# A change to a kernel

A Trainium2 kernel in raw Bass. Each change is traced through the code before it is run; then its result is given, and at the end why.

## The inputs

From the reference program:

~~~python
D_MODEL = 2048
BATCH = 1
SEQ = 256
DEPTH = 2
N_EVEN = (DEPTH + 1) // 2
N_ODD = DEPTH // 2
N_MEM = 256
ROPE_THETA = 500000.0
ROT_FRAC = 4
EPS = 1e-6
Q_BLOCK = 128
MLA_HEADS = 8
MLA_Q_RANK = 512
MLA_KV_RANK = 256
MLA_NOPE = 128
MLA_ROPE = 64
MLA_V = 128
MOBA_HEADS = 8
MOBA_DH = 128
MOBA_BLOCK = 256
MOBA_TOPK = 3
MOBA_QCHUNK = 32
SWA_HEADS = 16
SWA_KV_HEADS = 2
SWA_DH = 64
SWA_WINDOW = 128
DIL_HEADS = 6
DIL_DH = 128
DIL_PATTERNS = ((128, 1), (512, 4), (2048, 16))
MEM_HEADS = 4
MEM_DH = 128
MEMQ_W = MEM_HEADS * MEM_DH
EVEN_VW = MLA_HEADS * MLA_V + MOBA_HEADS * MOBA_DH + MEMQ_W
EVEN_SPLITS = (MLA_Q_RANK, MLA_KV_RANK, MLA_ROPE, 3 * MOBA_HEADS * MOBA_DH, MEMQ_W, EVEN_VW)
EVEN_IN = sum(EVEN_SPLITS)
ODD_VW = SWA_HEADS * SWA_DH + DIL_HEADS * DIL_DH + MEMQ_W
ODD_SPLITS = ((SWA_HEADS + 2 * SWA_KV_HEADS) * SWA_DH, 3 * DIL_HEADS * DIL_DH, MEMQ_W, ODD_VW)
ODD_IN = sum(ODD_SPLITS)
GRID_W = 64
CTX_LEN = 256
N_MIXERS = 2
N_LRU = (DEPTH + 1) // 2
def setup_inputs(seed=0):
    out = dict(first_inputs(seed))
    for name, value in second_inputs(seed + 1).items():
        if name != "x":
            out[name + "_2"] = value
    return out
def setup_inputs(seed=0):
    import zlib
    import numpy as np
    out = dict(_drawn_inputs(seed))
    spreads = {}
    factors = {'ev_norm_g': 8.0,
     'ev_q_norm_g': 8.0,
     'ev_kv_norm_g': 8.0,
     'ev_mem_norm_g': 8.0,
     'od_norm_g': 8.0,
     'od_sinks': 33.362,
     'od_mem_norm_g': 8.0,
     'final_norm_g': 2.807,
     'lru_conv_b_2': 3.117,
     'lru_gate_b_2': 25.695,
     'att_q_norm_2': 8.0,
     'att_k_norm_2': 8.0,
     'att_lambda_2': 6.981,
     'att_subln_2': 4.822}
    for name, (base, spread) in spreads.items():
        noise = np.random.default_rng([zlib.crc32(name.encode()), seed]).standard_normal(out[name].shape)
        drawn = base * np.exp(spread * noise) if base else spread * noise
        out[name] = __import__('jax').numpy.asarray(drawn.astype(out[name].dtype))
    for name, factor in factors.items():
        out[name] = (out[name] * factor).astype(out[name].dtype)
    return out
~~~

## The kernel

This version passes the check below. Parts that the changes do not touch are left out, as marked.

~~~python
import math
from contextlib import ExitStack
import numpy as np
import concourse.bass as bass
from concourse import mybir
F32 = mybir.dt.float32
F32R = mybir.dt.float32r
ACT = mybir.ActivationFunctionType
ALU = mybir.AluOpType
AX = mybir.AxisListType.X
P = 128
SEQ = 256
D = 2048
KT = D // P
TT = SEQ // P
EPS = 1e-6
NEG = -1e30
MLA_HEADS, MLA_QR, MLA_KVR, NOPE, ROPE, MLA_DV = 8, 512, 256, 128, 64, 128
# ... lines 19 to 22 left out
EV_CKV = MLA_QR
EV_KPE = EV_CKV + MLA_KVR
EV_LAT = EV_KPE + ROPE
EV_QKV = 0
EV_QM = EV_QKV + 3 * MOBA_HEADS * DH
EV_GATE = EV_QM + MEMW
EV_W = EV_GATE + EV_VW
# ... lines 30 to 38 left out
OD_GATE = OD_QM + MEMW
OD_VW = SWA_HEADS * SWA_DH + DIL_HEADS * DH + MEMW
OD_IN = OD_GATE + OD_VW
EV_QA = EV_QKV
EV_KVA = EV_QA + MLA_HEADS * (NOPE + ROPE)
# ... lines 44 to 47 left out
CHUNK = 512
SLOTS = 8
HIS = 4
UNIT = 2 * CHUNK
# ... lines 52 to 126 left out
MOBA = Heads("moba", "plain", EV_QKV, EV_QKV + 1024, EV_QKV + 2048, EV_GATE + EV_Y_B * P, EV_Y_B, "causal", SC128)
MLA = Heads("mla", "mla", EV_QA, EV_KVA, EV_KVA + NOPE, EV_GATE, 0, "causal", (NOPE + ROPE) ** -0.5)
SWA = [Heads(f"swa{j}", "swa", 512 * j, j, OD_VC + 64 * j, OD_GATE + 512 * j, 4 * j, "swa", SC64, sink=8 * j) for j in range(2)]
# ... lines 130 to 137 stand in the diff
        self.even = heads in (MEM_EV, MOBA, MLA)
MOD_UNITS = iter(range(8 * N_MOD))
def with_mod(units, pairs):
# ... lines 141 to 144 left out
    for k in range(n + 1):
        for _ in range(places.count(k)):
            out += [("mod", next(MOD_UNITS)), ("mod", next(MOD_UNITS))]
        out += units[k:k + 1]
    return out
def lay_turns(first, plan, units):
    turns, at = [], 0
    for j, (heads, i, counts, pairs) in enumerate(plan):
        gaps = []
# ... lines 154 to 177 left out
OD_TURNS = lay_turns(10, [(SWA[j], i, (1, 3, 2, 1), (0, 1, 1, 1)) for j in range(2) for i in range(4)]
# ... lines 179 to 182 left out
RING = []
# ... lines 184 to 214 left out
POS = {unit: at for at, unit in enumerate(RING)}
assert len(POS) == len(RING)
UNIT0 = {stage: POS[stage, 0] for stage in ("od_out", "lru_in", "lru_out", "att_in", "att_out")}
LO_BY = []
# ... lines 219 to 230 left out
SPLIT_UNITS = [U for U, by in enumerate(LO_BY) if by is not None]
# ... lines 232 to 246 left out
    return max(POS[stage, u] for u in range(c * units_of(stage), (c + 1) * units_of(stage))) + 1
# ... lines 248 to 251 left out
EVICTED = ([(stage, c) for stage in ("mkv0", "mkv1", "ev_a") for c in range(2)] + [("ev_b", c) for c in EV_PRE + EV_FILL]
           + [("uq", c) for c in range(3)] + [("ukv", c) for c in range(4)] + [("ev_b", 8)] + [("od_b", c) for c in OD_PRE + (8,) + OD_FILL] + [("od_c", 0)])
BANKS = {}
_turned = 0
for _g, _chunk in enumerate(EVICTED):
    if _g < 6:
        BANKS[_chunk] = (2 * (_g % 2), 2 * (_g % 2) + 1)
    elif _chunk == ("od_b", OD_PRE[0]):
        BANKS[_chunk] = (2, 7)
        _turned = 0
    else:
# ... lines 263 to 272 stand in the diff
    g = EVICTED.index((stage, c))
    held = [2 * e + w + 1 for e in range(g) for w in range(2) if BANKS[EVICTED[e]][w] == BANKS[stage, c][m]]
    return max(held) if held else 0
def rows_free(bank, before):
    return max(2 * e + w + 1 for e in range(EVICTED.index(before)) for w in range(2) if BANKS[EVICTED[e]][w] == bank)
# ... lines 278 to 286 left out
def value_chunk(turn):
# ... lines 288 to 290 left out
    if h is MLA:
        return "ukv", i
    return ("ev_b", 4 + i // 2) if h is MOBA else ("od_b", 6 if h is DIL else 2)
ROPES = ("kpe", "moba0", "moba1", "mla", "swa0", "swa1", "dil")
def roped(name):
    return ROPES.index(name) + 1
YT = [("ev", p, 4 + j % 4) for j, p in enumerate((8, 9))] + [("ev", p, 2 + p % 2) for p in (4, 5, 6, 7)] + [("ev", p, 6 + p % 2) for p in range(4)] \
# ... lines 298 to 304 stand in the diff
CTX_BEHIND = {27: (4,), 29: (5,), 31: (6,), 32: (7,), 33: (2,), 34: (0,), 35: (1, 3)}
def build(nc, t, consts, out):
    ctx = ExitStack()
    with ctx:
        def sb(name, shape, dtype=F32, owner=ctx):
            return owner.enter_context(nc.sbuf_tensor(name, shape, dtype))
        def sem(name):
            return ctx.enter_context(nc.semaphore(name))
        PS = ctx.enter_context(nc.psum_tensor("ps", [P, 8, CHUNK], F32))
        X = sb("x_res", [P, TT, D])
# ... lines 315 to 321 stand in the diff
        HS = sb("head_stats", [P, 2, 16])
        SC = sb("scalars", [P, 512])
        with ExitStack() as as_landed:
            RA = sb("ring", [P, SLOTS, UNIT], owner=as_landed)
        WL = sb("ring_lo", [P, SLOTS, UNIT], F32R)
        WH = sb("ring_hi", [P, HIS, UNIT], F32R)
        with ExitStack() as first:
            MKVB = sb("mem_kv", [P, 2 * TT * 2 * MEMW], owner=first)
            with ExitStack() as start:
                MEMB = sb("mem_rows", [P, TT * D], owner=start)
# ... lines 332 to 334 left out
            HB = sb("proj", [P, 12800], owner=first)
# ... lines 336 to 342 left out
        def raw(U, n=UNIT):
            return RA[:, U % SLOTS, 0:n]
        def high(U, n=UNIT):
            return WH[:, SPLIT_BEFORE[U] % HIS, 0:n]
        def low(U, n=UNIT):
# ... lines 348 to 363 left out
        ident = const("ident")
        SUBG, QG, KG, SINK = BC[:, 0:128], BC[:, 128:192], BC[:, 192:256], BC[:, 256:272]
        MKV = MKVB[:].rearrange("p (l t c) -> p l t c", l=2, t=TT)
        HE = HB[:, 0:TT * EV_W].rearrange("p (t c) -> p t c", c=EV_W)
        HO = HB[:, 0:TT * OD_IN].rearrange("p (t c) -> p t c", c=OD_IN)
        MEMX = MEMB[:].rearrange("p (t d) -> p t d", t=TT)
        GR = GRB[:].rearrange("p (v c) -> p v c", c=P)
        HQ = AR[:, 0:TT * EV_LAT].rearrange("p (t c) -> p t c", c=EV_LAT)
# ... lines 372 to 383 left out
        MODS_EV, MODS_OD = HB[:, TT * EV_W:TT * EV_W + CHUNK], a_qrt
# ... lines 385 to 395 left out
        LA = LAF.rearrange("p (d s) -> p d s", d=2)
        LW = LWF.rearrange("p (d s) -> p d s", d=2)
        LTAB = SC[:, 164:164 + 18 * 12].rearrange("p (k j) -> p k j", j=12)
# ... lines 399 to 404 stand in the diff
        G_LAT, G_CTX, G_ATT = BUF[:, 12288:14336], BUF[:, 14336:16384], BUF[:, 0:D]
        TMP_G = G_LAT.rearrange("p (j c) -> p j c", j=4)
        ONES = BUF[:, 17408:17536]
# ... lines 408 to 419 left out
        GACC = d_y[:, 3 * 1024:3 * 1024 + CHUNK]
        DSQ = BUF[:, 13312:16384]
        DT1, DT2 = d_qkt[:, 0:512], d_qkt[:, 512:1024]
        DS48, DS8 = SC[:, 0:48], SC[:, 48:56]
        DYH, DYL = FTH[:, :, 0:SEQ], FTL[:, :, 0:SEQ]
        s_mem = [sem(f"mem_landed{q}") for q in range(4)]
        s_first_rows = sem("first_vector_rows_loaded")
        s_const, s_consta, s_rows, s_x, s_bc, s_ctx, s_fg, s_cx2, s_out = map(sem, (
            "const_loaded", "first_const_loaded", "vector_rows_loaded", "x_loaded", "bcast_loaded",
# ... lines 429 to 435 stand in the diff
        s_rope, s_kpe, s_kpt = map(sem, ("rope_done", "kpe_transposed", "kpe_ready"))
        s_kd, s_kdt, s_kts, s_t1, s_qk, s_sc, s_sm, s_mx, s_ex, s_pt, s_pe, s_o, s_rl, s_ys, s_yt, s_yh, s_ye = map(sem, (
            "swa_keys_doubled", "swa_keys_transposed", "swa_keys_ready", "head_qk_transposed", "head_qk_ready", "head_scores",
            "head_masked", "head_max", "head_exp", "head_p_transposed", "head_p_ready", "head_out", "head_recip", "head_y",
            "y_pair_transposed", "y_pair_hi", "y_pair_lo"))
        s_sk, s_sk2, s_l2 = map(sem, ("sink_shifted", "sink_max", "sink_added"))
        s_mods, s_modt, s_modd, s_msc = map(sem, ("mod_rows_ready", "mod_summed", "mod_ready", "mod_scale_ready"))
        s_gm, s_gsum = map(sem, ("gate_mod_step", "gate_summed"))
        s_dve = sem("vector_step")
        s_lam, s_exl, s_ltab, s_xg, s_xn0, s_xn1 = map(sem, (
            "lru_decay_ready", "lru_exp_ready", "lru_table_ready", "x_times_final_g", "rows0_chunk_normalized", "rows1_chunk_normalized"))
        SQUARED = np.cumsum([2, 2, 4, 2, 2]).tolist()
        s_gw = [sem(f"gate_weights_landed{b}") for b in range(2)]
        s_ri = sem("last_gates_taken")
        s_cv, s_xc, s_gt, s_sg, s_gs, s_ab, s_w2a, s_w2, s_sqr, s_ix, s_b, s_sn, s_hsum, s_y, s_bv = map(sem, (
            "lru_conv_tap", "lru_conv", "lru_gates", "lru_sigmoids", "lru_silu", "lru_a", "lru_a2", "lru_1ma2", "lru_sqrt",
            "lru_ix", "lru_b", "lru_scan", "lru_sum", "lru_y", "lru_block_vectors"))
        s_yhi, s_ylo = map(sem, ("y_hi", "y_lo"))
        s_dg, s_gb, s_gbe = map(sem, ("gate_diag", "gate_bcast", "gate_bcast_ready"))
        s_dqe, s_dstep, s_tstep, s_pstep, s_dm, s_dp0, s_qn = map(sem, (
            "diff_chunk_evicted", "diff_head_step", "diff_tail_step", "diff_prep_step", "diff_qk_ms", "diff_qk_root", "diff_qk_normal"))
        s_e1, s_e2, s_e3, s_e4, s_e5, s_e8, s_e9, s_e10, s_e11, s_oe = map(sem, (
            "diff_qk_transposed", "diff_qk_ready", "diff_scores", "diff_max", "diff_exp", "diff_weights",
            "diff_w_transposed", "diff_w_ready", "diff_o", "diff_o_ready"))
        s_om, s_or, s_oy, s_dyt, s_dye = map(sem, ("diff_o_ms", "diff_o_root", "diff_y", "diff_y_transposed", "diff_y_ready"))
        s_osq = sem("diff_o_square")
# ... lines 462 to 469 left out
        def landed(U, i=None, per=0):
            return at(16 * (U // SLOTS + 1), i, 16 * per // SLOTS)
        def lo_made(U, i=None, per=0, turns=0):
# ... lines 473 to 475 left out
        def raw_free(U, i=None, per=0, turns=0):
            return s_wused, at(U + 1 - turns * per, i, per)
        @block.sync
        def _(sp):
            sp.dma_start(CST[:], consts[:, 0:NCONST_ALL]).then_inc(s_const, 16)
            def unit(U, w, k0, nk, col, n, i=None, per=0):
                dst = raw(U, nk * n).rearrange("p (k n) -> p k n", k=nk)
                cols = col if i is None else sp.snap(col)
# ... lines 484 to 494 left out
            def weights(U, stage, u):
                c, j = divmod(u, units_of(stage))
                if stage == "mod":
                    layer, chunk = MOD_CHUNK[c]
# ... lines 499 to 508 left out
            for U, (stage, u) in enumerate(RING[:FIRST_LOOPED]):
# ... lines 510 to 523 left out
                if U == 9:
                    sp.dma_start(SUBG, t["att_subln_2"][0].unsqueeze(0).to_broadcast([P, 128])).then_inc(s_bc, 16)
                    sp.dma_start(QG, t["att_q_norm_2"][0].unsqueeze(0).to_broadcast([P, 64])).then_inc(s_bc, 16)
                    sp.dma_start(KG, t["att_k_norm_2"][0].unsqueeze(0).to_broadcast([P, 64])).then_inc(s_bc, 16)
                    sp.dma_start(LV, t["att_lambda_2"][0].rearrange("a b -> (a b)").unsqueeze(0).to_broadcast([P, 256])).then_inc(s_bc, 16)
                    sp.dma_start(SINK, t["od_sinks"][0].unsqueeze(0).to_broadcast([P, 16])).then_inc(s_bc, 16)
# ... lines 530 to 574 left out
            for c in range(4):
                cols = slice(c * CHUNK, (c + 1) * CHUNK)
                if c < 3:
                    sp.wait_ge(s_re, RES0["att_out"] + c + 1)
                    sp.dma_start(ov[:, :, cols], X[:, :, cols]).then_inc(s_out, 16)
                else:
                    for tt in range(TT):
                        sp.wait_ge(s_re, RES0["att_out"] + 4 + tt)
                        sp.dma_start(ov[:, tt, cols], X[:, tt, cols]).then_inc(s_out, 16)
            sp.wait_ge(s_out, 80)
        @block.tensor
        def _(pe):
            def split_ready(U, i=None, per=0):
                pe.wait_ge(*lo_made(U, i, per))
            def multiply(U, k0, nk, kt, n, tiles, x, i=None, per=0, hold=None, order=None, tile_done=None):
# ... lines 590 to 595 left out
                for m, bank in tiles:
                    if hold is not None and m in hold:
                        pe.wait_ge(*hold[m])
# ... lines 599 to 604 left out
                mm.then_inc(s_wused, used_by(U))
# ... lines 606 to 609 left out
            def xt(k, m):
                cols = slice(k * SEQ + m * P, k * SEQ + (m + 1) * P)
                return ATH[:, cols], ATL[:, cols]
            def project(stage, u, x=xt):
                c, j = divmod(u, units_of(stage))
                hold = {m: (s_ge, bank_free(stage, c, m)) for m in range(TT) if bank_free(stage, c, m)} if j == 0 else None
# ... lines 616 to 622 left out
            def out_of_even(u):
                c, j = divmod(u, 10)
                banks = ((0, 1), (4, 5), (2, 6), (0, 1))[c]
                hold = {8: {m: (s_ge, evicted("ev_b", 8)) for m in range(TT)}, 20: {m: (s_ye, 10) for m in range(TT)},
                        30: {m: (s_re, RES0["ev_out"] + 1) for m in range(TT)}}.get(u)
                pe.wait_ge(s_ye, YT_AT["ev", j] + 1)
# ... lines 629 to 631 left out
            def to_features(rows, first=0, count=8, before=None):
                for j in range(first, first + count):
# ... lines 634 to 638 left out
                    for k in range(2):
                        for tt in range(TT):
                            col = (k * TT + tt) * P
                            mm = pe.transpose(PS[:, 4 + q % 4, col:col + P], rows(tt, 2 * j + k), ident)
                    mm.then_inc(s_xt, 1)
                    fills[0] += 1
            def tiles_of(rows):
                return lambda tt, k: rows[:, tt, k * P:(k + 1) * P]
            def features_ready(ahead=0):
                pe.wait_ge(s_xl, fills[0] - ahead)
# ... lines 649 to 670 stand in the diff
                bank = YT[j][2]
                H, gate = (HE, EV_GATE) if layer == "ev" else (HO, OD_GATE)
                before = [e for e in range(j) if YT[e][2] == bank]
                if before:
                    pe.wait_ge(s_ye, before[-1] + 1)
                for k in range(2):
                    for tt in range(TT):
                        c = gate + (2 * p + k) * P
                        mm = pe.transpose(PS[:, bank, (k * TT + tt) * P:(k * TT + tt + 1) * P], H[:, tt, c:c + P], ident)
# ... lines 680 to 690 left out
            def head_turn(turn):
                h, i, n0 = turn.heads, turn.i, 2 * turn.number
                H = HE if turn.even else HO
# ... lines 694 to 700 left out
                if h is MLA:
                    pe.wait_ge(s_ge, evicted("ukv", i))
                for a in range(1 if h.pair else 2):
# ... lines 704 to 706 left out
                    if not h.pair:
                        for tt in range(TT):
                            k = h.k + (2 * i + a) * kv_width
                            rows = H[:, tt, k:k + P] if h.mem is None else MKV[:, h.mem, tt, k:k + P]
# ... lines 711 to 753 left out
                for a in range(2):
                    pe.wait_ge(s_pe, n0 + a + 1)
                    v = h.v if h.pair else h.v + (2 * i + a) * kv_width
                    for tt in range(TT):
                        kts = [kt for kt, t_ in h.blocks if t_ == tt]
                        for kt in kts:
                            rows = H[:, kt, v:v + w] if h.mem is None else MKV[:, h.mem, kt, v:v + w]
                            mm = pe.matmul(PS[:, 6 + a, tt * P:tt * P + w], PT[:, a, h.p_at(kt, tt):h.p_at(kt, tt) + P], rows,
                                           start=(kt == 0), stop=(kt == kts[-1]))
                    mm.then_inc(s_o, 1)
                if turn is OD_TURNS[-1]:
                    y_transposes_of("od", 1)
                    y_transposes_of("od", 2)
# ... lines 767 to 773 stand in the diff
            pe.wait_ge(s_first_rows, 16 * len(VECTORS[0]))
            pe.transpose(PS[:, 2, 0:VEC_ROWS[0]], GR[0:VEC_ROWS[0], 0, :], ident[0:VEC_ROWS[0], 0:VEC_ROWS[0]]).then_inc(s_vt, 1)
            def mem0(k, m):
                return xt(k, m)
            def mem1(k, m):
                cols = slice(k * SEQ + m * P, k * SEQ + (m + 1) * P)
                return M1H[:, cols], M1L[:, cols]
# ... lines 781 to 783 left out
            for u in range(8):
# ... lines 785 to 787 left out
                if u == 4:
# ... lines 789 to 791 left out
                    mm.then_inc(s_vt, 1)
            pe.wait_ge(s_vec, 4)
# ... lines 794 to 804 left out
            project_chunk("ev_a", 0)
            project_chunk("ev_a", 1)
            project_chunk("ev_b", 6)
# ... lines 808 to 814 stand in the diff
            for tt in range(TT):
                mm = pe.transpose(PS[0:ROPE, 7, tt * P:(tt + 1) * P], HQ[:, tt, EV_KPE:EV_KPE + ROPE], ident)
            mm.then_inc(s_kpe, 1)
# ... lines 818 to 823 left out
            fill([("ukv", 0)])
# ... lines 825 to 828 left out
            pe.wait_ge(s_ye, 2)
# ... lines 830 to 838 left out
            pe.wait_ge(s_ye, 6)
            fill(OUT_MID)
            assert fills[0] == FEATURES_OD
            def x_added(c):
                return lambda j: pe.wait_ge(s_re, RES0["ev_out"] + c + 1)
# ... lines 844 to 850 left out
            pe.wait_ge(s_re, RES0["ev_out"] + 3)
# ... lines 852 to 864 left out
            for j in range(2):
                for tt in range(TT):
                    mm = pe.transpose(PS[:, 5, (j * TT + tt) * P:(j * TT + tt + 1) * P], KD[:, j, tt, :], ident)
            mm.then_inc(s_kdt, 1)
            for turn in OD_TURNS:
                head_turn(turn)
            def od_out(u):
                c, j = divmod(u, 9)
                hold = None
# ... lines 874 to 880 stand in the diff
                od_out(p)
                for q in (range(3, 5), range(5, 7), range(7, 9))[p] if p < 3 else ():
                    if q == 3:
# ... lines 884 to 887 left out
            for u in range(9, 27):
                od_out(u)
# ... lines 890 to 895 left out
            def lru_first(part, half, lat):
                U = UNIT0["lru_in"] + part * 2 + half
                split_ready(U)
                if not lat:
                    pe.wait_ge(s_xl, FEATURES_CTX + (4 if half else 8))
                    if part == 0:
                        pe.wait_ge(s_re, RES0["od_out"] + 3)
                    else:
                        pe.wait_ge(s_re, RES0["od_out"] + 4)
# ... lines 905 to 912 left out
                if lat:
                    mm.then_inc(s_wused, 1)
# ... lines 915 to 939 left out
            def lru_products(b, i=None):
                n = lambda plus: at(b + plus, i, 2)
                pe.wait_ge(s_xc, n(1))
                for part in range(2):
                    if part:
                        pe.wait_ge(s_gs, n(1))
                    for half in range(2):
# ... lines 947 to 954 left out
                        mm.then_inc(s_wused, 1)
# ... lines 956 to 977 left out
            for u in range(8):
# ... lines 979 to 982 left out
                multiply(UNIT0["lru_out"] + u, 2 * u, 2, KT, CHUNK, all_tiles(0), lru_y,
                         hold={m: (s_ri, m + 1) for m in range(4)} if u == 0 else None)
            for j in range(6, 8):
                gate_row(j, j % 4, j - 3)
            for u in range(8):
                multiply(UNIT0["lru_out"] + 8 + u, 2 * u, 2, KT, CHUNK, all_tiles(1), ft,
                         hold={m: (s_gbe, 5 + m) for m in range(4)} if u == 0 else None)
            pe.wait_ge(s_re, RES0["lru_out"] + 1)
            product("lru_out", 2, KT, CHUNK, all_tiles(2), ft)
            pe.wait_ge(s_re, RES0["lru_out"] + 2)
            product("lru_out", 3, KT, CHUNK, [(2, 2), (3, 3)], ft)
            lat = fills[0]
            def lat_normal(j):
                pe.wait_ge(s_re, RES0["lru_out"] + 3)
# ... lines 997 to 1004 left out
            def att_unit(i, u):
                part, v = divmod(u, 8)
                hold = None
# ... lines 1008 to 1012 left out
                elif part == 1:
                    tiles = [(m, m) for m in range(4)]
                    if v == 0:
                        hold = {0: (s_re, RES0["att_out"]) if first else (s_dqe, i * 4 + 4), 2: (s_dqe, i * 4 + 5)}
                elif part == 2:
                    tiles = [(m, 4 + m) for m in range(4)]
                    if v == 0 and not first:
                        hold = {0: (s_e5, i * 8 + 8), 2: (s_e10, i * 8 + 8), 3: (s_oe, i * 8 + 8)}
# ... lines 1021 to 1067 left out
            def y_transposes(i, bank):
                pe.wait_ge(s_oy, i + 1)
                for j in range(4):
                    for tt in range(TT):
                        col = (j % 2 * TT + tt) * P
                        mm = pe.transpose(PS[:, bank + j // 2, col:col + P], OS[:, tt, j * P:(j + 1) * P], ident)
                mm.then_inc(s_dyt, 1)
# ... lines 1075 to 1081 stand in the diff
                    att_unit(i, u)
                if heads:
                    pe.wait_ge(s_dqe, i * 4 + 6)
# ... lines 1085 to 1094 left out
            for u in range(8):
                if u == 0:
                    pe.wait_ge(s_re, RES0["att_out"] - 1)
# ... lines 1098 to 1158 left out
            for j in range(2 * OUT_AHEAD - 1, len(OUT_UNITS)):
                c, u = OUT_UNITS[j]
                if c >= 2 and u == 0:
                    pe.wait_ge(s_re, RES0["att_out"] + c - 1)
                out_unit(j)
        @block.scalar
        def _(act):
            row = 0
            for name, layer, n in VECTORS[0]:
                act.dma_start(GR[row:row + n, 0, :], t[name][layer].rearrange("(r c) -> r c", c=P)).then_inc(s_first_rows, 16)
                row += n
            def hi(U, n=UNIT, i=None, per=0):
                act.wait_ge(s_w[U % SLOTS], landed(U, i, per))
                if SPLIT_BEFORE[U] >= HIS:
                    act.wait_ge(s_wused, at(SPLIT_UNITS[SPLIT_BEFORE[U] - HIS] + 1, i, per))
                act.copy(high(U, n), raw(U, n)).then_inc(s_hi, 1)
# ... lines 1175 to 1190 left out
            sums = [0]
            def chunk_squares(tiles, sums_of, c, junk):
                for tt in range(TT):
                    if sums[0]:
                        act.wait_ge(s_sqc, sums[0])
# ... lines 1196 to 1212 left out
            def evict(stage, c):
                act.wait_ge(s_gd, EVICTED.index((stage, c)) + 1)
                r, j0, n, silu = {"mkv0": 0, "mkv1": 0, "ev_a": 1, "ev_b": 1, "uq": 2, "ukv": 2, "od_b": 3, "od_c": 3}[stage], 0, CHUNK, False
                cols = slice(c * CHUNK, (c + 1) * CHUNK)
                if stage in ("mkv0", "mkv1"):
                    rows = MKV[:, 0 if stage == "mkv0" else 1]
                elif stage == "ev_a":
                    rows, cols, n = HQ, slice(EV_CKV, EV_LAT) if c else slice(0, MLA_QR), EV_LAT - EV_CKV if c else MLA_QR
                elif stage == "ev_b":
                    rows, silu = HE, c >= EV_GATE // CHUNK
                elif stage == "uq":
                    rows, cols = HE, slice(EV_QA + c * CHUNK, EV_QA + (c + 1) * CHUNK)
                elif stage == "ukv":
                    rows, j0, cols = HE, 2, slice(EV_KVA + c * CHUNK, EV_KVA + (c + 1) * CHUNK)
                elif stage == "od_b":
                    rows, silu = HO, c >= OD_GATE // CHUNK
                else:
                    rows, silu, n, cols = HO, True, OD_IN % CHUNK, slice(OD_IN // CHUNK * CHUNK, OD_IN)
                if stage in ("uq", "od_b"):
                    act.wait_ge(s_rs, r + 1)
                for m in range(TT):
                    if m:
                        act.wait_ge(s_wused, multiplied(stage, c))
# ... lines 1236 to 1243 left out
            def y_hi_of(layer, p):
                j = YT_AT[layer, p]
                act.wait_ge(s_yt, j + 1)
                act.copy(ATH[:, 2 * p * SEQ:(2 * p + 2) * SEQ], PS[:, YT[j][2], :]).then_inc(s_yh, 1)
# ... lines 1248 to 1282 left out
            act.wait_ge(s_vec, 1)
# ... lines 1284 to 1300 left out
            for u in range(8, 16):
# ... lines 1302 to 1304 left out
                if u == 13:
                    act.wait_ge(s_cond, 1)
                    act.wait_ge(s_vec, 4)
                    act.activation(CS[:, 0:2 * KT].rearrange("p (k v) -> p k v", v=2), GT[:, VEC_AT["c_2"]:VEC_AT["c_2"] + 32].rearrange("p (v k) -> p k v", v=2), ACT.Silu).then_inc(s_cs, 1)
                if u == 15:
                    act.wait_ge(s_lam, 1)
                    act.activation(SC[:, 0:32], SC[:, 0:32], ACT.Exp, scale=-1.0)
                    act.activation(SC[:, 64:66], SC[:, 64:66], ACT.Exp).then_inc(s_exl, 1)
# ... lines 1313 to 1414 left out
            def rows1_normalized(c):
                cols = slice(c * CHUNK, (c + 1) * CHUNK)
# ... lines 1417 to 1477 left out
            def gate_rows_out(dest, j, bank):
                act.wait_ge(s_gb, j + 1)
                act.copy(dest[:, j % 4 * CHUNK:(j % 4 + 1) * CHUNK], PS[:, bank, :]).then_inc(s_gbe, 1)
# ... lines 1481 to 1489 left out
            def lru_squares(c):
                act.wait_ge(s_re, RES0["lru_out"] + c + 1)
# ... lines 1492 to 1499 left out
            act.wait_ge(s_re, RES0["lru_out"] + 4)
# ... lines 1501 to 1511 left out
            act.wait_ge(s_re, RES0["lru_out"] + 5)
# ... lines 1513 to 1518 left out
            def take_chunk(i, part, dest, tiles, bank, silu=False):
                if isinstance(i, int):
                    act.wait_ge(s_wused, att_at(i - silu, 8 * part + 7) + 1)
                else:
                    act.wait_ge(s_wused, i * ATT_RING + (att_at(i, 8 * part + 7) + 1 - (ATT_RING if silu else 0)))
# ... lines 1524 to 1633 left out
        def _(dve):
            steps = [0]
            def link(ins):
                steps[0] += 1
                ins.then_inc(s_dve, 1)
                dve.wait_ge(s_dve, steps[0])
# ... lines 1640 to 1661 left out
            def mean_square_of_chunks(r, sums_of, summed):
                dve.wait_ge(s_sqc, summed)
                link(dve.tensor_reduce(ST[:, r, 0:TT], sums_of, AX, ALU.add))
                dve.tensor_scalar(ST[:, r, 0:TT], ST[:, r, 0:TT], 1.0 / D, EPS, ALU.mult, ALU.add).then_inc(s_ms, 1)
# ... lines 1666 to 1680 left out
            def rope(name, x, table, rot, lead):
# ... lines 1682 to 1693 left out
                for tt in range(TT):
# ... lines 1695 to 1698 left out
                    link(dve.tensor_tensor(out=v, in0=ra, in1=rb, op=ALU.add))
                if name is not None:
                    dve.sem_inc(s_rope, 1)
            def residual_add(stage, c):
                dve.wait_ge(s_wused, multiplied(stage, c))
                for m in range(TT):
                    x = X[:, m, c * CHUNK:(c + 1) * CHUNK]
# ... lines 1706 to 1720 stand in the diff
                if (stage, u) in (("ev_b", 8 * 4 + 1), ("ev_b", 8 * 5 + 1)):
                    half = u // 8 - 4
                    dve.wait_ge(s_ge, evicted("ev_b", 2 + half))
                    rope(f"moba{half}", lambda tt: HE[:, tt, 0:2048].rearrange("p (z h c) -> p z h c", z=2, c=DH)[:, :, 4 * half:4 * half + 4, 0:32],
                         "r32", 32, (2, 4))
                elif (stage, u) == ("ukv", 0):
# ... lines 1727 to 1751 left out
            def y_lo_of(layer, p):
                j = YT_AT[layer, p]
                cols = slice(2 * p * SEQ, (2 * p + 2) * SEQ)
                dve.wait_ge(s_yh, j + 1)
                dve.tensor_tensor(out=ATL[:, cols], in0=PS[:, YT[j][2], :], in1=ATH[:, cols].bitcast(F32), op=ALU.subtract).then_inc(s_ye, 1)
            def head_turn(turn):
                h, i, n0 = turn.heads, turn.i, 2 * turn.number
                H = HE if turn.even else HO
# ... lines 1760 to 1796 left out
                for a in range(2):
                    dve.wait_ge(s_o, n0 + a + 1)
                    if h.pair:
                        dve.tensor_tensor(out=LS[:, a, :], in0=LS[:, a, :], in1=ES[:, a, :], op=ALU.add).then_inc(s_l2, 1)
# ... lines 1801 to 1817 left out
            dve.wait_ge(s_vt, 1)
            dve.tensor_copy(GT[:, 0:VEC_ROWS[0]], PS[:, 2, 0:VEC_ROWS[0]]).then_inc(s_vec, 1)
            x_hi = lambda j: ATH[:, j * 2 * SEQ:(j + 1) * 2 * SEQ]
            x_lo = lambda j: ATL[:, j * 2 * SEQ:(j + 1) * 2 * SEQ]
            mem_hi = lambda j: M1H[:, j * 2 * SEQ:(j + 1) * 2 * SEQ]
            mem_lo = lambda j: M1L[:, j * 2 * SEQ:(j + 1) * 2 * SEQ]
            for j in range(3):
                split_features(x_hi, x_lo, TMP_X, j, 1)
# ... lines 1826 to 1833 stand in the diff
            dve.wait_ge(s_vt, 2)
            for v, rows in enumerate(VEC_ROWS[1:], 1):
                dve.tensor_copy(GT[:, VEC_COL[v]:VEC_COL[v] + rows], PS[:, 3, v * P:v * P + rows]).then_inc(s_vec, 1)
            dve.wait_ge(s_vec, 4)
# ... lines 1838 to 1851 left out
            dve.tensor_reduce(SC[:, 64:66], LVP.rearrange("p (z c) -> p z c", z=2), AX, ALU.add).then_inc(s_lam, 1)
# ... lines 1853 to 1872 left out
            link(dve.tensor_scalar(acc, z2, 1.0 / 19, 1.0 / 17, ALU.mult, ALU.add))
            for k in range(15, 0, -2):
                link(dve.tensor_tensor(out=acc, in0=acc, in1=z2, op=ALU.mult))
                link(dve.tensor_scalar(acc, acc, 1.0 / k, None, ALU.add))
            link(dve.tensor_tensor(out=acc, in0=acc, in1=z, op=ALU.mult))
            link(dve.tensor_scalar(z, SC[:, 32:64], 0.0, None, ALU.max))
            link(dve.scalar_tensor_tensor(out=acc, in0=acc, scalar=2.0, in1=z, op0=ALU.mult, op1=ALU.add))
            lo_to(36)
            link(dve.memset(LTAB[:], 0.0))
            for first, n, src in ((0, 4, vec("lru_conv_w_2", 0, 64)), (4, 1, vec("lru_conv_b_2", 0, 16)), (5, 4, vec("lru_gate_b_2", 0, 64))):
# ... lines 1883 to 1888 stand in the diff
            rope("kpe", lambda tt: HQ[:, tt, EV_KPE:EV_KPE + ROPE].unsqueeze(1), "mla", ROPE, (1,))
            lo_to(58)
            mean_square(2, [(2, MLA_QR), (2, MLA_KVR)])
# ... lines 1892 to 1932 left out
            for turn in OD_TURNS:
                head_turn(turn)
            for p in range(3, 9, 2):
                follow([("od_out", (p - 3) // 2)])
                y_lo_of("od", p)
                y_lo_of("od", p + 1)
            follow([("od_out", u) for u in range(3, 6)])
            dve.wait_ge(s_modd, N_MOD)
            for l in range(2):
                for w in range(2):
                    j = 2 * l + w
                    dve.scalar_tensor_tensor(out=MSC[:, 16 * j:16 * j + 16], in0=MODT[:, l, KT:2 * KT, w], scalar=1.0,
                                             in1=vec("norm_g_2", 16 * l, 16), op0=ALU.add, op1=ALU.mult).then_inc(s_msc, 1)
            def normalized(dest, rows, r, cols=slice(0, D)):
                dve.wait_ge(s_rs, r + 1)
                for tt in range(TT):
                    ins = dve.tensor_scalar(dest[:, tt, cols], rows[:, tt, cols], ST[:, r, tt:tt + 1], None, ALU.mult)
                ins.then_inc(s_xn, 1)
            O = SPLIT_BEFORE[UNIT0["od_out"]]
# ... lines 1952 to 1969 left out
            dve.wait_ge(s_re, RES0["od_out"] + 4)
# ... lines 1971 to 1987 left out
            def rows0_normalized(c):
                cols = slice(c * CHUNK, (c + 1) * CHUNK)
                dve.tensor_scalar(XN[:, 0, cols], XG[:, 0, cols], ST[:, 5, 2:3], None, ALU.mult).then_inc(s_xn0, 1)
# ... lines 1991 to 1999 left out
            def conv(n, b):
                dve.wait_ge(s_wused, n(0) * 4 + (UNIT0["lru_in"] + 2))
# ... lines 2002 to 2005 left out
                dve.tensor_scalar(xc, u, taps[:, 2:3], taps[:, 4:5], ALU.mult, ALU.add).then_inc(s_cv, 1)
# ... lines 2007 to 2011 left out
            def decays(n, b):
# ... lines 2013 to 2015 left out
                dve.scalar_tensor_tensor(out=LWF, in0=LTMP, scalar=1.0, in1=LWF, op0=ALU.add, op1=ALU.mult).then_inc(s_w2, 1)
                dve.tensor_tensor(out=SG, in0=PS[:, 2 + b, :], in1=SG, op=ALU.mult).then_inc(s_gs, 1)
            def recur(n):
# ... lines 2019 to 2030 left out
                dve.tensor_tensor(out=HSC[:, 0, :], in0=HSC[:, 0, :], in1=HSC[:, 1, :], op=ALU.add).then_inc(s_hsum, 1)
# ... lines 2032 to 2076 left out
            def gated_residual(stage, c, used, tiles, gates, bank, rows, scratch, again=0):
                cols = slice(c * CHUNK, (c + 1) * CHUNK)
                q = RES0[stage] + c + again
                dve.wait_ge(s_wused, used)
                dve.wait_ge(s_gbe, rows)
                dve.wait_ge(s_re, q)
# ... lines 2083 to 2085 left out
                dve.wait_ge(s_rh, q + 1 - RES0["lru_out"])
# ... lines 2087 to 2089 left out
                ins.then_inc(s_re, 1)
# ... lines 2091 to 2128 left out
                def link(ins):
                    done[0] += 1
                    ins.then_inc(s, 1)
                    dve.wait_ge(s, i * per + done[0])
# ... lines 2133 to 2138 left out
            def gate_mod(i, g):
# ... lines 2140 to 2145 left out
                for k in range(2 * g, 2 * g + 2):
                    rows, by, acc = raw(U)[:, k % 2 * CHUNK:(k % 2 + 1) * CHUNK], CS[:, 2 * k:2 * k + 1], GACC
# ... lines 2148 to 2161 left out
            def maxima(i, s, ahead=0):
                dve.wait_ge(s_e3, i * 8 + (8 * ahead + s + 1))
                dve.tensor_reduce(NM[:, s % 2, :], PS[:, 4:6, :], AX, ALU.max, negate=True).then_inc(s_e4, 1)
            def combine(i, s, link):
# ... lines 2166 to 2170 left out
                dve.scalar_tensor_tensor(out=DE[:, a, 0, :], in0=DE[:, a, 0, :], scalar=RL[:, a, 0:1], in1=DE[:, a, 1, :],
                                         op0=ALU.mult, op1=ALU.add).then_inc(s_e8, 1)
# ... lines 2173 to 2177 left out
            def outputs_square(i, link):
# ... lines 2179 to 2181 left out
                dve.tensor_scalar(DS8, DS8, 1.0 / P, EPS, ALU.mult, ALU.add).then_inc(s_om, 1)
# ... lines 2183 to 2190 left out
            def qk_square(i, link):
# ... lines 2192 to 2194 left out
                dve.tensor_scalar(DS48, DS48, 1.0 / ATT_DH, EPS, ALU.mult, ALU.add).then_inc(s_dm, 1)
# ... lines 2196 to 2202 left out
            def qk_rotate(tile, link):
                x = RQK[:, tile, :]
                cos = axial[:, tile % 2, 0].rearrange("p a y f -> p (a y f)").unsqueeze(1).to_broadcast([P, 8, ATT_DH])
                parts = lambda v: v.rearrange("p (h a y f) -> p h a y f", h=8, a=2, y=2)
# ... lines 2207 to 2336 left out
        def _(pool):
# ... lines 2338 to 2355 left out
            for c in range(3):
                cols = slice(c * CHUNK, (c + 1) * CHUNK)
# ... lines 2358 to 2400 left out
~~~

## The check

Each version is built for the chip and then run in the instruction-level simulator with its race detector on. The run must end, and the outputs must be finite and agree with the reference within bounds. A version can fail by a data race, a semaphore race, a deadlock, NaN or inf, wrong values, a read of memory that it has not written, or a refusal by the build. The simulator fills memory that was never written with NaN and refuses most reads of bytes that still belong to an earlier tile.

## Change 1, to the kernel above

~~~diff
--- before.py
+++ after.py
@@ -130,8 +130,15 @@
 DIL = Heads("dil", "plain", OD_QD, OD_KD, OD_VD, OD_GATE + OD_Y_D * P, OD_Y_D, "dil", SC128)
 MEM_OD = Heads("mem_od", "plain", OD_QM, 0, MEMW, OD_GATE + OD_Y_M * P, OD_Y_M, None, SC128, mem=1)
 N_MOD = 21
-MODS_OF_EVEN = 12
-MOD_CHUNK = [(0, m) for m in range(10)] + [(1, 11)] + [(1, m) for m in range(8)] + [(0, 10), (0, 11)]
+MOD_CHUNK = [(0, m) for m in range(12)] + [(1, m) for m in range(8)] + [(1, 11)]
+MOD_SLOTS = 4
+MOD_COLS = 2 * MOD_SLOTS
+N_ROUND = -(-N_MOD // MOD_SLOTS)
+ROUNDS_OF_EVEN = 3
+def round_chunks(r):
+    return range(r * MOD_SLOTS, min((r + 1) * MOD_SLOTS, N_MOD))
+def round_end(r):
+    return 8 * round_chunks(r)[-1] + 7
 class Turn:
     def __init__(self, number, heads, i, gaps):
         self.number, self.heads, self.i, self.gaps = number, heads, i, gaps
@@ -263,10 +270,10 @@
         BANKS[_chunk] = (_turned % 3, (_turned + 1) % 3)
         _turned += 2
 LAST_OF = {multiplied(*chunk) - 1: chunk for chunk in EVICTED}
-ROWS_BY = {next(s for s in SPLIT_UNITS if s > POS["mod", 8 * m + 7]): m for m in range(N_MOD)}
-SUMS_BY = {max(s for s in SPLIT_UNITS if s < POS["mod", 8 * m + 8]): m for m in range(N_MOD - 1)}
-SUMS_BY[POS[OD_TURNS[-1].gaps[1][1]]] = N_MOD - 1
-assert len(ROWS_BY) == len(SUMS_BY) == N_MOD and all(r <= s for r, s in zip(sorted(ROWS_BY), sorted(SUMS_BY)))
+ROWS_BY = {next(s for s in SPLIT_UNITS if s > POS["mod", round_end(r)]): r for r in range(N_ROUND)}
+SUMS_BY = {max(s for s in SPLIT_UNITS if s < POS["mod", round_end(r) + 1]): r for r in range(N_ROUND - 1)}
+SUMS_BY[POS[OD_TURNS[-1].gaps[1][1]]] = N_ROUND - 1
+assert len(ROWS_BY) == len(SUMS_BY) == N_ROUND and all(r <= s for r, s in zip(sorted(ROWS_BY), sorted(SUMS_BY)))
 def evicted(stage, c):
     return 2 * EVICTED.index((stage, c)) + 2
 def bank_free(stage, c, m):
@@ -298,7 +305,7 @@
     + [("od", p, (0, 4, 5, 2, 4, 5, 2, 4, 5)[p]) for p in range(9)]
 YT_AT = {(layer, p): j for j, (layer, p, _) in enumerate(YT)}
 RES0 = {"ev_out": 0, "od_out": 4, "lru_out": 8, "att_out": 13}
-MODS_BEFORE_MLA = sum(POS["mod", 8 * m + 7] < POS["ukv", 0] for m in range(N_MOD))
+ROUNDS_BEFORE_MLA = sum(POS["mod", round_end(r)] < POS["ukv", 0] for r in range(N_ROUND))
 FEATURES_LAT, FEATURES_OD, FEATURES_CTX = 24, 27, 35
 LAT_BEHIND = {2: (), 3: (0, 1), 4: (2, 3), 5: (4,), 6: (5, 6), 7: (7,)}
 ROWS_IN_KEYS = {5: (0, 1), 6: (2, 3), 7: (4, 5), 8: (6,), 9: (7,)}
@@ -315,7 +322,7 @@
         CST = sb("consts", [P, NCONST_ALL])
         GT = sb("vectors_t", [P, VEC_COL[-1]])
         CS = sb("cond_t", [P, 2 * KT + 32])
-        SEL = sb("row_sums", [P, 3])
+        SEL = sb("row_sums", [P, 1])
         MODT = sb("mod_t", [P, 2, 48, 2])
         BC = sb("bcast", [P, 272])
         ST = sb("stats", [P, 9, 4])
@@ -399,6 +406,7 @@
         BV = SC[:, 380:404].rearrange("p (b j) -> p b j", b=2)
         NSINK = SC[:, 404:436].rearrange("p (h t) -> p h t", t=TT)
         NLAM = SC[:, 436:437]
+        CZ = SC[:, 0:(KT + 1) * MOD_COLS - 2]
         SQX, SQL, SQC, SQG = (SC[:, j:j + 8].rearrange("p (t c) -> p t c", t=TT) for j in (72, 56, 64, 80))
         XG, JUNK_C = XN, BUF[:, 16384:16384 + CHUNK]
         MSC = SC[:, 440:504]
@@ -429,7 +437,7 @@
             "ctx_loaded", "final_g_loaded", "ctx_loaded_again", "out_stored"))
         s_w = [sem(f"weights_landed{j}") for j in range(SLOTS)]
         s_hi, s_lo, s_lop, s_wused = map(sem, ("weights_hi", "weights_lo_by_vector", "weights_lo_by_gpsimd", "weight_units_used"))
-        s_vt, s_vec, s_cond, s_cs = map(sem, ("vectors_transposed", "vectors_ready", "cond_hi", "cond_ready"))
+        s_vt, s_vec, s_cond, s_cs, s_cz = map(sem, ("vectors_transposed", "vectors_ready", "cond_hi", "cond_ready", "cond_spaced"))
         s_sq, s_sqc, s_ms, s_rt, s_rs = map(sem, ("squares_summed", "chunk_squares_summed", "mean_square", "root_taken", "rstd_ready"))
         s_xn, s_xt, s_tmp, s_xh, s_xl = map(sem, ("rows_normalized", "rows_transposed", "features_scaled", "features_hi", "features_lo"))
         s_gd, s_ge, s_rh, s_re = map(sem, ("chunk_first_tile_done", "chunk_evicted", "residual_gated", "residual_added"))
@@ -649,22 +657,21 @@
             MB = 3
             def fill_mod(u):
                 m, j = divmod(u, 8)
+                r, slot = divmod(m, MOD_SLOTS)
                 U = POS["mod", u]
-                if j == 0 and m:
-                    pe.wait_ge(s_modd, m)
+                if slot == 0 and j == 0 and r:
+                    pe.wait_ge(s_modd, r)
                 pe.wait_ge(s_w[U % SLOTS], landed(U))
                 for k in range(2 * j, 2 * j + 2):
-                    g = 32 * (k % 4)
-                    mm = pe.matmul(PS[g:g + 32, MB, :], CS[:, 2 * k:2 * k + 32], raw(U)[:, k % 2 * CHUNK:(k % 2 + 1) * CHUNK],
-                                   start=(k < 4), stop=(k >= KT - 4))
+                    g, first = 32 * (k % 4), (k + 1) * MOD_COLS - 2 - 2 * slot
+                    mm = pe.matmul(PS[g:g + MOD_COLS, MB, :], CZ[:, first:first + MOD_COLS], raw(U)[:, k % 2 * CHUNK:(k % 2 + 1) * CHUNK],
+                                   start=(slot == 0 and k < 4), stop=(m == round_chunks(r)[-1] and k >= KT - 4))
                 mm.then_inc(s_wused, 1)
-            def sum_mod(m, bank=MB):
-                pe.wait_ge(s_mods, m + 1)
-                if m:
-                    pe.wait_ge(s_modd, m)
-                rows = MODS_EV if m < MODS_OF_EVEN else MODS_OD
+            def sum_mod(r, bank=MB):
+                pe.wait_ge(s_mods, r + 1)
+                rows = MODS_EV if r < ROUNDS_OF_EVEN else MODS_OD
                 for j in range(4):
-                    mm = pe.matmul(PS[:, bank, 2 * j:2 * j + 2], rows[:, j * P:(j + 1) * P], SEL[:, 0:2], start=True, stop=True)
+                    mm = pe.transpose(PS[:, bank, j * P:(j + 1) * P], rows[:, j * P:(j + 1) * P], ident)
                 mm.then_inc(s_modt, 1)
             def y_transposes_of(layer, p):
                 j = YT_AT[layer, p]
@@ -767,7 +774,7 @@
                 fill(turn.gaps[3])
                 if turn is MLA_TURNS[1]:
                     pe.wait_ge(s_ge, evicted("ukv", 3))
-                    pe.wait_ge(s_mods, MODS_BEFORE_MLA)
+                    pe.wait_ge(s_mods, ROUNDS_BEFORE_MLA)
                     y_transposes_of("ev", 4)
                     y_transposes_of("ev", 5)
             pe.wait_ge(s_const, 16)
@@ -808,7 +815,7 @@
             pe.wait_ge(s_ge, evicted("ev_a", 1))
             assert fills[0] == FEATURES_LAT
             to_features(tiles_of(HQ), 0, 3)
-            pe.wait_ge(s_cs, 1)
+            pe.wait_ge(s_cz, 1)
             fill(EV_SECOND)
             pe.wait_ge(s_rope, roped("kpe"))
             pe.wait_ge(s_tmp, FEATURES_LAT + 3)
@@ -874,7 +881,7 @@
                 if u == 0:
                     hold = {1: (s_ge, evicted("od_c", 0))}
                 elif j == 0:
-                    hold = {m: (s_re, RES0["od_out"] + c - 1) for m in range(TT)} if c >= 2 else {0: (s_ye, len(YT)), 1: (s_modd, N_MOD)}
+                    hold = {m: (s_re, RES0["od_out"] + c - 1) for m in range(TT)} if c >= 2 else {0: (s_ye, len(YT)), 1: (s_modd, N_ROUND)}
                 multiply(POS["od_out", u], 2 * j, 2, 18, CHUNK, [(m, 2 * (c % 2) + m) for m in range(TT)], xt, hold=hold)
             for p in range(9):
                 pe.wait_ge(s_ye, YT_AT["od", p] + 1)
@@ -1075,7 +1082,7 @@
             def gate_sums(i):
                 pe.wait_ge(s_gm, i * 16 + 16)
                 for k in range(4):
-                    mm = pe.matmul(PS[:, 7, 2 * P + k:2 * P + k + 1], GACC[:, k * P:(k + 1) * P], SEL[:, 2:3], start=True, stop=True)
+                    mm = pe.matmul(PS[:, 7, 2 * P + k:2 * P + k + 1], GACC[:, k * P:(k + 1) * P], SEL[:, 0:1], start=True, stop=True)
                 mm.then_inc(s_gsum, 1)
             def projections_behind(i, heads):
                 for u in range(16, 24):
@@ -1706,15 +1713,21 @@
                     bank = 4 + m if (stage, c) == ("ev_out", 1) else 2 * (c % 2) + m if stage == "od_out" else ((0, 1), None, (2, 6), (0, 1))[c][m]
                     ins = dve.tensor_tensor(out=x, in0=PS[:, bank, :], in1=x, op=ALU.add)
                 ins.then_inc(s_re, 1)
-            def mod_rows(m):
-                dve.wait_ge(s_wused, POS["mod", 8 * m + 7] + 1)
-                dve.tensor_copy(MODS_EV if m < MODS_OF_EVEN else MODS_OD, PS[:, 3, :]).then_inc(s_mods, 1)
-            def mod_columns(m, bank=3):
-                dve.wait_ge(s_modt, m + 1)
-                layer, c = MOD_CHUNK[m]
+            def mod_rows(r):
+                dve.wait_ge(s_wused, POS["mod", round_end(r)] + 1)
+                dve.tensor_copy(MODS_EV if r < ROUNDS_OF_EVEN else MODS_OD, PS[:, 3, :]).then_inc(s_mods, 1)
+            def mod_columns(r, bank=3):
+                dve.wait_ge(s_modt, r + 1)
+                n = len(round_chunks(r))
+                layer, c = MOD_CHUNK[round_chunks(r)[0]]
                 first = VEC_AT["mod_b_2"] + 48 * layer + 4 * c
-                sums = PS[:, bank, 0:8].rearrange("p (k w) -> p k w", w=2)
-                dve.tensor_tensor(out=MODT[:, layer, 4 * c:4 * c + 4, :], in0=sums, in1=GT[:, first:first + 4].unsqueeze(2).to_broadcast([P, 4, 2]),
+                cols = MODT[:, layer, 4 * c:4 * c + 4 * n, :]
+                parts = PS[:, bank, :].rearrange("p (b g q) -> p b g q", b=4, g=4)
+                for w in range(2):
+                    ins = dve.tensor_reduce(cols[:, :, w].rearrange("p (s b) -> p s b", b=4),
+                                            parts[:, :, :, w:2 * n:2].rearrange("p b g s -> p s b g"), AX, ALU.add)
+                link(ins)
+                dve.tensor_tensor(out=cols, in0=cols, in1=GT[:, first:first + 4 * n].unsqueeze(2).to_broadcast([P, 4 * n, 2]),
                                   op=ALU.add).then_inc(s_modd, 1)
             def ropes_behind(stage, u):
                 heads = lambda H, first, end, c: (lambda tt: H[:, tt, first:end].rearrange("p (h c) -> p h c", c=c))
@@ -1826,8 +1839,7 @@
                 lo_to(j + 1)
             dve.memset(CS[:], 0.0).then_inc(s_cond, 1)
             dve.wait_ge(s_const, 16)
-            dve.tensor_reduce(SEL[:, 0:2], ident.rearrange("p (g w) -> p w g", g=4)[:, 0:2, :], AX, ALU.add)
-            dve.memset(SEL[:, 2:3], 1.0)
+            dve.memset(SEL[:], 1.0)
             for u in range(5):
                 split_features(x_hi, x_lo, TMP_X, 3 + u, 1)
                 lo_to(4 + u)
@@ -1883,6 +1895,10 @@
                 dve.tensor_copy(LTAB[:, 0:KT, first:first + n], src.rearrange("p (j k) -> p k j", j=n))
             link(dve.tensor_scalar(LTAB[:, 0:KT, 9:11], acc.rearrange("p (d k) -> p k d", d=2), -LRU_C, None, ALU.mult))
             dve.sem_inc(s_ltab, 1)
+            link(dve.memset(CZ, 0.0))
+            dve.wait_ge(s_cs, 1)
+            dve.tensor_copy(CZ[:, MOD_COLS - 2:].rearrange("p (k q) -> p k q", q=MOD_COLS)[:, :, 0:2],
+                            CS[:, 0:2 * KT].rearrange("p (k v) -> p k v", v=2)).then_inc(s_cz, 1)
             lo_to(52)
             dve.wait_ge(s_consta, 16)
             dve.wait_ge(s_ge, evicted("ev_a", 1))
~~~

### Trace

1. The hunks in the diff's order:
 - `MOD_CHUNK` is reordered, and 21 chunks are grouped in rounds of 4 (`MOD_SLOTS`, `MOD_COLS`=8, `N_ROUND`=6, `ROUNDS_OF_EVEN`=3).
 - `ROWS_BY` and `SUMS_BY` are now keyed by rounds.
 - `ROUNDS_BEFORE_MLA` replaces the chunk count.
 - `SEL` shrinks to [P,1].
 - `CZ` is a view of `SC[:, 0:134]`.
 - Semaphore `s_cz` is new.
 - `fill_mod` accumulates 4 chunks in bank 3; `sum_mod` uses transposes.
 - The PE wait in an MLA turn moves to `ROUNDS_BEFORE_MLA`.
 - The PE wait before `EV_SECOND` moves from `s_cs` to `s_cz`.
 - The `od_out` hold moves to `(s_modd, N_ROUND)`.
 - `gate_sums` reads `SEL[:, 0:1]`.
 - `mod_rows` and `mod_columns` work per round; a reduce over groups is added.
 - `SEL` is all ones.
 - DVE fills `CZ`.

2. Is the chunk set the same? The old list was (0,0..9), (1,11), (1,0..7), (0,10), (0,11); the new one is (0,0..11), (1,0..7), (1,11). Both have 21 members and the same set. Rounds: r0 = layer 0 chunks 0-3, r1 = 4-7, r2 = 8-11, r3 = layer 1 chunks 0-3, r4 = 4-7, r5 = (1,11) alone. Each is contiguous within one layer, so `first` and `4*c:4*c+4*n` cover the right columns. For r5, n=1 and columns 44-47 fit the 48. The loader reads `MOD_CHUNK[c]`, so weights follow.

3. Do the `CZ` windows hold the right vectors? The copy puts `CS[2k:2k+2]` at 6+8k. The matmul takes `first` = 8(k+1)-2-2*slot. For k=0, slot 0, the window is 6..13 with data at offsets 0,1. For k=9, slot 2, it is 74..81 with data 78,79 at offsets 4,5. For k=15, slot 0, it is 126..133, exactly the end of 134. For k=0, slot 3, it is 0..7 with data at offsets 6,7. The previous pair (8k-2, 8k-1) lies below the lowest start 8k, and the next pair at 8k+14 lies past the end. Every other column is zero from the memset, so slots do not mix.

4. Accumulation in bank 3: `start=(slot == 0 and k < 4)` clears one quadrant each, g = 0, 32, 64, 96. By the Trainium skill's PSUM page, `first_mm` clears the bank over the quadrants written, so the four groups are independent. Later matmuls of slots 0-3 add to the same 8 rows across 512 columns. Only rows g..g+7 are written, while `mod_rows` copies all 128 partitions. Are rows 8..31 never written? `BANKS` gives bank 3 to chunk index 3 (`mkv1`, c=1) with 512 columns on 128 partitions before any mod, so these rows hold finite old data. The transpose sends them to columns q≥8 of each group, and `w:2*n:2` stops at 7. They are not used.

5. `sum_mod` lost its `s_modd` wait. Could the transpose of round r overwrite bank 3 while `mod_columns(r-1)` reads it? `fill_mod` of round r waits `s_modd >= r` at slot 0, j 0, earlier on the same PE queue. `s_mods >= r+1` orders the DVE copy before the transposes. This closes.

6. `mod_columns`: `parts` is [P, 4, 4, 32]; the input becomes p s b g with g reduced, and the output is [P, n, 4] with stride 2. It is one PSUM input and an fp32 output in SBUF, which is legal for VectorE. `link(ins)` waits for the second reduce before the bias add; the engine queue is FIFO and the second reduce is the last, so the reads of both halves follow.

7. Who else uses `SC[:, 0:134]` while `CZ` lives? ScalarE's `Exp` on `SC[:,0:32]` and `SC[:,64:66]` raises `s_exl`; the memset of `CZ` comes after the chain on `acc`, every link of which is waited. `SQX`, `SQL`, `SQC`, `SQG` at 56..87 overlap `CZ`; `SQL` fits `lru_squares`, which waits on `lru_out`. The callers for `SQX` are left out, so no collision is shown. `s_cz` is raised on the copy, itself after a linked memset and a wait on `s_cs`; PE waits `s_cz` before `EV_SECOND`. The writer comes before the first reader.

8. `SEL`: the ones column moved from 2 to 0, and `gate_sums` reads `SEL[:, 0:1]`. The shape is [P,1] and the memset fills it. No printed line still reads column 1 or 2.

9. `s_modd` now has which total? The only printed increment is the bias add in `mod_columns`, `.then_inc(s_modd, 1)`, once per round. `SUMS_BY` has N_ROUND entries, as the assertion states; N_ROUND = -(-21//4) = 6. So the final value is 6: after r0 it is 1, after r3 it is 4, after r5 it is 6.

10. Do all waits on `s_modd` fit 6? `fill_mod` waits at most for r=5. The PE hold in `od_out` waits `N_ROUND`=6. The vector block, after `follow([("od_out", u) for u in range(3, 6)])`, still reads:
 `dve.wait_ge(s_modd, N_MOD)`
 No hunk touches it: the last hunk ends at `lo_to(52)` and the `ev_a` wait, well before this line. `N_MOD = 21` is kept in the diff, since `N_ROUND` and `MOD_UNITS` are built from it.

11. Can another increment fill the gap from 6 to 21? Step 9's source is on the DVE queue itself, and `mod_columns` is indexed by rounds; a call with r≥6 would make `round_chunks(r)` empty and index `[0]` of nothing. So the semaphore stays at 6. DVE stops at this wait, and the `MSC` writes with `s_msc`, `od_out`'s residual adds and all of the second part never run. PE, ACT and SP then stop behind it; SP's output store stands behind a wait on `s_re` for `RES0["att_out"] + c + 1`, which never comes.

12. Does `s_mods` have a similar leftover? It reaches 6; the MLA-turn wait uses `ROUNDS_BEFORE_MLA`, which counts rounds, and `sum_mod` waits at most 6. Clean.

13. Weighing: arithmetic, bank sharing and the `CZ` layout hold on the printed lines. The unchanged `s_modd` wait for 21 against a maximum of 6 is met on every schedule, before any final output is stored. The forecast is a hang of the vector engine, with the others stopping behind it.

Verdict before the run: it deadlocks (chance of passing: 3 in 100).

### Result

The version deadlocked.

~~~text
DeadlockException: Deadlock detected!
simulate(): machine quiescent with 30 timeline(s) still parked — deadlock:
  core 0 I-1036: parked on SemWait { wait: SyncWait { sync_type: semaphore, id: 125, ant_name: Some("weight_units_used"), wait_mode: sem_ge_imm, wait_value: Some(476), wait_reg: None }, receive_overhead_ns: 0 }
  core 0 I-14145: parked on SemWait { wait: SyncWait { sync_type: semaphore, id: 125, ant_name: Some("weight_units_used"), wait_mode: sem_ge_imm, wait_value: Some(476), wait_reg: None }, receive_overhead_ns: 8 }
  core 0 I-17257: parked on SemWait { wait: SyncWait { sync_type: semaphore, id: 170, ant_name: Some("mod_ready"), wait_mode: sem_ge_imm, wait_value: Some(21), wait_reg: None }, receive_overhead_ns: 7 }
[cut]
~~~

## Trying a fix

Steps 10 and 11 found this fault. The cut message parks one wait on `mod_ready`, which is `s_modd`, at 21, the value of `N_MOD`; six rounds raise it only to `N_ROUND`. The waits on `weight_units_used` for 476 are likely downstream. The vector block must count rounds.

~~~diff
--- before.py
+++ after.py
@@ -1954,5 +1954,5 @@
                 y_lo_of("od", p + 1)
             follow([("od_out", u) for u in range(3, 6)])
-            dve.wait_ge(s_modd, N_MOD)
+            dve.wait_ge(s_modd, N_ROUND)
             for l in range(2):
                 for w in range(2):
~~~

The vector block then waits for 6, the count that the last call of `mod_columns` reaches, and every column of `MODT` is in place before `MSC` is written. The other printed waits on `s_modd` already count rounds. The risk is a second fault hidden so far: a left-out line that still counts chunks, or a left-out user of `SC[:, 0:134]` while `CZ` is read. Neither shows on the printed lines, so a pass is likelier than not. Chance of passing: 77 in 100.

The patched version passed the check.

The run confirms that the wait now ends and that the outputs agree; the patched version was not run on a chip. The patch cures the fault and gives up nothing of the change. The forecast's "every column of `MODT` is in place" is false: `MOD_CHUNK` holds 21 of the 24 chunks, so `mod_columns` never writes columns 32 to 43 of layer 1, and the lines that write `MSC` read only columns 16 to 31 of each layer. No run tested the other hunks alone.

## Why change 1 failed

A wait above the total of all increments never ends, on any schedule. The two counts, 6 and 21, come from the code, and the message shows the wait for 21 parked. Before the change each chunk raised `s_modd` once, so the same line waited for exactly the total. The Trainium skill's "Debugging Trainium Hangs" page lists unsatisfiable semaphore waits as a cause of hangs, so a chip would hang too (not run).

The trace in hindsight. The verdict was right, by the true cause. Step 10 decided it by finding the unedited line against the total of step 9.

One slip: step 1 says that the two maps are "now keyed by rounds". In `{next(s for s in SPLIT_UNITS ...): r ...}` the keys are split units and the values are rounds; nothing rested on it.

Steps 4 and 7 lean on left-out lines, the ring order and the `SQX` callers. Step 11's list of stopped engines is not shown by the cut message. The patched version keeps the `CZ`, `SEL` and bank 3 changes, so its pass settles those doubts for the simulator only.

To carry over. When a change makes a semaphore count groups instead of items, list every wait on that semaphore across all engines, including lines no hunk touches, and restate each value as the group that the waiter needs. A value above the new total of increments never comes; a stale value within the total may end, but may name the wrong group.
